# A change to a kernel

A Trainium2 kernel in Tile. Each change is traced through the code before it is run; then its result is given, and at the end why.

## The inputs

From the reference program:

~~~python
D_MODEL = 1024
BATCH = 1
SEQ = 1024
DEPTH = 1
CHUNK = 64
MIX_WIDTH = D_MODEL
POOL_WIDTH = D_MODEL // 2
POOL_GROUPS = 4
POOL_GROUP_DIM = POOL_WIDTH // POOL_GROUPS
POOL_WINDOWS = (2, 4, 8, 16)
GDN_WIDTH = MIX_WIDTH - POOL_WIDTH
GDN_HEADS = 4
GDN_HEAD_DIM = GDN_WIDTH // GDN_HEADS
CONV_WIDTH = 4
D_FF = 4 * D_MODEL
EPS = 1e-6
IN_WIDTH = POOL_WIDTH + 4 * GDN_WIDTH + 2 * GDN_HEADS
kernel_name = "hybrid_pool_gdn_trunk"
_drawn_inputs = setup_inputs
def setup_inputs(seed: int = 0) -> dict:
    key = jax.random.key(seed)
    ks = jax.random.split(key, 16)
    nrm = jax.random.normal
    H, Dh = GDN_HEADS, GDN_HEAD_DIM
    x = nrm(ks[0], (BATCH, SEQ, D_MODEL), jnp.float32)
    norm_mix = 1.0 + 0.02 * nrm(ks[1], (DEPTH, D_MODEL), jnp.float32)
    w_in = nrm(ks[2], (DEPTH, D_MODEL, IN_WIDTH), jnp.float32) * D_MODEL ** -0.5
    conv_w = nrm(ks[3], (DEPTH, CONV_WIDTH, 3 * GDN_WIDTH), jnp.float32) * CONV_WIDTH ** -0.5
    w_pool = nrm(ks[4], (DEPTH, POOL_GROUPS, POOL_GROUP_DIM, POOL_GROUP_DIM), jnp.float32) * POOL_GROUP_DIM ** -0.5
    pool_scale = 1.0 + 0.1 * nrm(ks[5], (DEPTH, POOL_WIDTH), jnp.float32)
    a_log = jnp.log(jax.random.uniform(ks[6], (DEPTH, H), jnp.float32, 1.0, 16.0))
    dt = jnp.exp(jax.random.uniform(ks[7], (DEPTH, H), jnp.float32, math.log(1e-3), math.log(1e-1)))
    dt_bias = dt + jnp.log(-jnp.expm1(-dt))
    gdn_norm = 1.0 + 0.02 * nrm(ks[8], (DEPTH, Dh), jnp.float32)
    w_out = nrm(ks[9], (DEPTH, MIX_WIDTH, D_MODEL), jnp.float32) * MIX_WIDTH ** -0.5
    norm_mlp = 1.0 + 0.02 * nrm(ks[10], (DEPTH, D_MODEL), jnp.float32)
    w_up = nrm(ks[11], (DEPTH, D_MODEL, D_FF), jnp.float32) * D_MODEL ** -0.5
    w_down = nrm(ks[12], (DEPTH, D_FF, D_MODEL), jnp.float32) * D_FF ** -0.5
    norm_final = 1.0 + 0.02 * nrm(ks[13], (D_MODEL,), jnp.float32)
    return {"x": x, "norm_mix": norm_mix, "w_in": w_in, "conv_w": conv_w, "w_pool": w_pool,
            "pool_scale": pool_scale, "a_log": a_log, "dt_bias": dt_bias, "gdn_norm": gdn_norm,
            "w_out": w_out, "norm_mlp": norm_mlp, "w_up": w_up, "w_down": w_down,
            "norm_final": norm_final}
def setup_inputs(seed=0):
    import zlib
    import numpy as np
    out = dict(_drawn_inputs(seed))
    spreads = {}
    factors = {'norm_mix': 3.284,
     'gdn_norm': 20.044,
     'norm_mlp': 11.431,
     'norm_final': 20.313,
     'pool_scale': 2.874}
    for name, (base, spread) in spreads.items():
        noise = np.random.default_rng([zlib.crc32(name.encode()), seed]).standard_normal(out[name].shape)
        drawn = base * np.exp(spread * noise) if base else spread * noise
        out[name] = __import__('jax').numpy.asarray(drawn.astype(out[name].dtype))
    for name, factor in factors.items():
        out[name] = (out[name] * factor).astype(out[name].dtype)
    return out
~~~

## The kernel

This version passes the check below. Parts that the changes do not touch are left out, as marked.

~~~python
from contextlib import ExitStack
import concourse.bass as bass
import concourse.tile as tile
from concourse import mybir
from concourse._compat import with_exitstack
F32 = mybir.dt.float32
F32R = mybir.dt.float32r
F16 = mybir.dt.float16
AF = mybir.ActivationFunctionType
ALU = mybir.AluOpType
PSUM = bass.MemoryType.PSUM
P = 128
D = 1024
S = 1024
FF = 4096
KT = D // P
NT = S // P
NH = 4
HALF = 512
CH = HALF // P
EPS = 1e-6
@with_exitstack
def hybrid_trunk(ctx, tc, x, norm_mix, w_in, conv_w, w_pool, pool_scale, a_log, dt_bias,
                 gdn_norm, w_out, norm_mlp, w_up, w_down, norm_final, out):
    nc = tc.nc
    V, A, G, T = nc.vector, nc.scalar, nc.gpsimd, nc.tensor
# ... lines 27 to 40 left out
    x2, out2 = x[0], out[0]
    w_in2, w_out2, w_up2, w_down2 = w_in[0], w_out[0], w_up[0], w_down[0]
    def opened(**kw):
        c = tc.tile_pool(**kw)
        return c, c.__enter__()
    def close(c):
        c.__exit__(None, None, None)
    const = ctx.enter_context(tc.tile_pool(name="const", bufs=1))
    ws = ctx.enter_context(tc.tile_pool(name="ws", bufs=2))
    big = ctx.enter_context(tc.tile_pool(name="big", bufs=9))
    psa = ctx.enter_context(tc.tile_pool(name="psa", bufs=2, space=PSUM))
    def acc_bank():
        return psa.tile([P, HALF], F32, name="acc", tag="acc")
    def big_tile(nm, shape, dt=F32):
        return big.tile([P] + shape, dt, name=nm, tag="big")
    xin = {}
    def load_x(i):
        xin[i] = []
        for j in range(2):
            t = big_tile("xin", [2, D])
            for e in range(2):
                r0 = (CH * i + 2 * j + e) * P
                nc.sync.dma_start(out=t[:, e, :], in_=x2[r0:r0 + P, :])
            xin[i].append(t)
    ident = const.tile([P, P], F32, name="ident")
    G.memset(ident, 1.0)
    G.affine_select(ident, ident, pattern=[[-1, P]], compare_op=ALU.is_equal, fill=0.0, base=0, channel_multiplier=1)
    mhalf = const.tile([P, 4], F32, name="mhalf")
    G.memset(mhalf, -0.5)
    gpc, gp = opened(name="gp", bufs=1, side="right")
    psgc, psg = opened(name="psg", bufs=6, space=PSUM)
    upc, upp = opened(name="up", bufs=1)
    cvc, cvp = opened(name="cv", bufs=2, side="right")
    def turned(nm, *srcs):
        n = sum(src.shape[0] for src in srcs)
        rows = cvp.tile([n, P], F32, name=f"r{nm}", tag="cy")
        r0 = 0
        for src in srcs:
            nc.sync.dma_start(out=rows[r0:r0 + src.shape[0]], in_=src)
            r0 += src.shape[0]
        return rows, const.tile([P, n], F32, name=nm)
    def turn_rows(rows, cols):
        n = cols.shape[-1]
        pc = work_bank()
        T.transpose(pc[:, :n], rows, ident[:n, :n])
        A.copy(cols, pc[:, :n])
    def work_bank():
        return psg.tile([P, HALF], F32, name="bank", tag="bank")
# ... lines 89 to 91 left out
    last = {}
    def split_w(src, shape, eng, hp=None, ht="wh", lt="wl", bufs=5, rp=None, rbufs=3):
        raw = (rp or ws).tile(shape, F32, name="raw", tag="raw", bufs=rbufs)
        last["load"] = nc.sync.dma_start(out=raw, in_=src)
        hp = hp or ws
        hi = hp.tile(shape, F32R, name=ht, tag=ht, bufs=bufs)
        lo = hp.tile(shape, F32R, name=lt, tag=lt, bufs=bufs)
        A.copy(hi, raw)
        eng.tensor_tensor(lo, raw, hi.bitcast(F32), op=ALU.subtract)
        return hi, lo
    def mm3(acc, wh, wl, mh, ml, first, last, goes_on=False):
        T.matmul(acc, wh, mh, first, False, goes_on)
        T.matmul(acc, wh, ml, False, False, goes_on)
        T.matmul(acc, wl, mh, False, last, goes_on)
    def mm3_steps(acc, wh, wl, mh, ml, first, last):
        T.matmul(acc, wh, mh, start=first, stop=False)
        yield
        T.matmul(acc, wh, ml, start=False, stop=False)
        yield
        T.matmul(acc, wl, mh, start=False, stop=last)
        yield
    def rsqrt(s):
        n = s.shape[-1]
        last["rsqrt"] = G.tensor_tensor(s, s, mhalf[:, :n], op=ALU.pow)
    def rms_rstd(src, junk, st):
        A.activation(junk, src, AF.Square, accum_out=st)
        V.tensor_scalar(st, st, 1.0 / D, EPS, op0=ALU.mult, op1=ALU.add)
        rsqrt(st)
    def rms_tokens(src, xn):
        st = ws.tile([P, 1], F32, name="st", tag="st", bufs=4)
        rms_rstd(src, xn, st)
        V.tensor_scalar(xn, src, st, None, op0=ALU.mult)
    def turn(xs, k, pt, js=range(4)):
        for j in js:
            T.transpose(pt[:, j * P:(j + 1) * P], xs[j][:, k * P:(k + 1) * P], ident)
    def weigh(pt, k, hi, lo, nw):
        A.activation(hi, pt, AF.Copy, scale=nw[:, k:k + 1])
        last["lo"] = V.scalar_tensor_tensor(lo, pt, nw[:, k:k + 1], hi, op0=ALU.mult, op1=ALU.subtract)
    def u_part(i, q):
        return [upp.tile([P, 4, HALF], F32R, name=f"u{m}{i}", tag=f"u{m}", bufs=2) for m in "hl"]
    def norm_u(i):
        xs = []
        for j in range(2):
            xn = big_tile("xn", [2, D])
            for e in range(2):
                rms_tokens(xin[i][j][:, e, :], xn[:, e, :])
                xs.append(xn[:, e, :])
# ... lines 139 to 141 left out
    banks = [acc_bank() if k < 2 else work_bank() for k in range(KT)]
    for j in range(4):
        for k in range(KT):
            turn(xs, k, banks[k], [j])
    for q in range(2):
        th, tl = u_part(0, q)
        for k in range(4):
            weigh(banks[4 * q + k], 4 * q + k, th[:, k, :], tl[:, k, :], nmix)
            u[0][0].append(th[:, k, :])
            u[0][1].append(tl[:, k, :])
    wv = w_in2.rearrange("(k p) c -> p k c", p=P)
    def in_weights(col, eng):
        return [split_w(wv[:, 2 * b:2 * b + 2, col:col + 256], [P, 2, 256], eng) for b in range(4)]
    first_weights = in_weights(512 + 512, G)
    ready = ExitStack()
    for what in ("load", "rsqrt", "lo"):
        ready.enter_context(tc.issue_after(last[what].ins))
    rows, cols = turned("cols", conv_w[0].rearrange("i (t p) -> (i t) p", p=P),
                        pool_scale[0].rearrange("(k p) -> k p", p=P), gdn_norm,
                        norm_mlp[0].rearrange("(k p) -> k p", p=P))
    pscale, gnorm, nmlp = cols[:, 48:52], const.tile([P, 1], F32, name="gnorm"), cols[:, 53:61]
    alog_b = const.tile([P, NH], F32, name="alog_b")
# ... lines 164 to 172 stand in the diff
    V.tensor_scalar(alog_b, alog_b, -1.0, None, op0=ALU.mult)
# ... lines 174 to 197 stand in the diff
        G.memset(m3[:, :, b:2 * b], -1.0)
        G.affine_select(m3, m3, pattern=[[-2 * b, nb], [0, 2 * b]], compare_op=ALU.is_ge, fill=0.0, base=0,
                        channel_multiplier=1)
# ... lines 201 to 213 stand in the diff
        flags[name] = T.now + after
    def start(g):
        strands.append([g, T.now])
    def advance():
        for st in strands:
            if isinstance(st[1], str):
                if st[1] not in flags:
                    continue
                st[1] = flags[st[1]]
            if st[1] <= T.now:
                try:
                    r = next(st[0])
                    st[1] = r if isinstance(r, str) else T.now + r
                except StopIteration:
                    strands.remove(st)
                return True
        return False
    def run(dense):
        for r in dense:
            until = T.now + (r if isinstance(r, float) else 0.0)
            while T.now < until or isinstance(r, str) and not flags.get(r, T.now + 1) <= T.now:
                if not advance():
                    T.now += 0.1
            while advance():
                pass
    def finish():
        while strands:
            if not advance():
                T.now += 0.1
# ... lines 243 to 249 stand in the diff
            T.matmul(pa[:16], wab[:, k, :], lo[k], start=False, stop=(k == KT - 1))
        abT = cvp.tile([16, HALF], F32, name="abT", tag="cy")
        A.copy(abT, pa[:16])
        yield 1.5
# ... lines 254 to 262 stand in the diff
        beta, kds, egl, eg, neg = (small(nm, keep=True) for nm in ("beta", "kds", "egl", "eg", "neg"))
        V.tensor_tensor(ga, ab[:, :, 0:4], dtb_b.unsqueeze(1).broadcast_to(sm), op=ALU.add)
        V.tensor_scalar(gs, ga, -1.0, None, op0=ALU.mult)
        V.tensor_tensor(gs, ga, gs, op=ALU.max)
        A.activation(ge, gs, AF.Exp, scale=-1.0)
        V.tensor_scalar(gu, ge, 1.0, None, op0=ALU.add)
        V.tensor_scalar(gs, gu, -1.0, None, op0=ALU.add)
        V.tensor_tensor(gs, ge, gs, op=ALU.subtract)
        V.reciprocal(gr, gu)
        V.tensor_tensor(gs, gs, gr, op=ALU.mult)
        A.activation(gu, gu, AF.Ln)
        V.tensor_tensor(gu, gu, gs, op=ALU.add)
        V.tensor_scalar(ga, ga, 0.0, None, op0=ALU.max)
        V.tensor_tensor(ga, ga, gu, op=ALU.add)
        V.tensor_tensor(ga, ga, alog_b.unsqueeze(1).broadcast_to(sm), op=ALU.mult)
        V.tensor_copy(g_hi, ga)
        V.tensor_tensor(g_lo, ga, g_hi, op=ALU.subtract)
        A.activation(ge, ab[:, :, 4:8], AF.Exp, scale=-1.0)
        V.tensor_scalar(ge, ge, 1.0, None, op0=ALU.add)
        V.reciprocal(beta, ge)
        yield 6.0
        pg = work_bank()
        n = CH * NH
        for o, w in ((0, u_r), (n, ones_r), (2 * n, upto_r)):
            for first, g in ((True, g_hi), (False, g_lo)):
                T.matmul(pg[:, o:o + n], w, g.rearrange("p c h -> p (c h)"), start=first, stop=not first)
        A.activation(kds, pg[:, 0:n].rearrange("p (c h) -> p c h", h=NH), AF.Exp)
        V.tensor_tensor(kds, kds, beta, op=ALU.mult)
        A.activation(egl, pg[:, n:2 * n].rearrange("p (c h) -> p c h", h=NH), AF.Exp)
        A.activation(eg, pg[:, 2 * n:3 * n].rearrange("p (c h) -> p c h", h=NH), AF.Exp)
        V.tensor_scalar(neg, eg, -1.0, None, op0=ALU.mult)
        res[i] = g_hi, g_lo, beta, kds, egl, eg, neg
        done(f"gates{i}", 1.5)
    def conv_silu(i, acc, t, dst):
        cr = cvp.tile([P, 3 + HALF], F32, name="cr", tag="cr")
        if i == 0:
            V.memset(cr[:, 0:3], 0.0)
        else:
            V.tensor_copy(cr[:, 0:3], chalo[:, t, :])
        A.copy(cr[:, 3:], acc)
        if i == 0:
            V.tensor_copy(chalo[:, t, :], cr[:, HALF:HALF + 3])
        cy = cvp.tile([P, HALF], F32, name="cy", tag="cy")
        tap = [cols[:, e * 12 + t:e * 12 + t + 1] for e in range(4)]
        A.activation(cy, acc, AF.Copy, scale=tap[3])
        for e in range(3):
            V.scalar_tensor_tensor(cy, cr[:, e:e + HALF], tap[e], cy, op0=ALU.mult, op1=ALU.add)
        A.activation(dst, cy, AF.Tanh, scale=0.5)
        V.scalar_tensor_tensor(dst, dst, 1.0, cy, op0=ALU.add, op1=ALU.mult)
    def pool_group(i, acc, g, dst):
        w = 2 << g
        W = 16 + HALF
        pr = cvp.tile([P, W], F32, name="pr", tag="cr")
        if i == 0:
            V.memset(pr[:, 0:16], 0.0)
        else:
            V.tensor_copy(pr[:, 0:16], phalo[:, g, :])
        A.copy(pr[:, 16:], acc)
        if i == 0:
            V.tensor_copy(phalo[:, g, :], pr[:, HALF:HALF + 16])
        cur, n = pr, 1
        while n < w:
            nxt = cvp.tile([P, W], F32, name="nxt", tag="cy")
            V.tensor_copy(nxt[:, 0:n], cur[:, 0:n])
            V.tensor_tensor(nxt[:, n:], cur[:, n:], cur[:, :W - n], op=ALU.add)
# ... lines 328 to 334 stand in the diff
            o = 32
        V.scalar_tensor_tensor(pr[:, o:], cur[:, o:], 1.0 / w, pr[:, o:], op0=ALU.mult, op1=ALU.subtract)
        wr = cvp.tile([P, P], F32, name="wr", tag="wr", bufs=1)
        nc.sync.dma_start(out=wr, in_=w_pool[0, g])
        wgh = cvp.tile([P, P], F32R, name="wgh", tag="wgh", bufs=1)
        wgl = cvp.tile([P, P], F32R, name="wgl", tag="wgl", bufs=1)
        V.tensor_copy(wgh, wr)
        V.tensor_tensor(wgl, wr, wgh, op=ALU.subtract)
        ph = cvp.tile([P, HALF], F32R, name="ph", tag="ph", bufs=1)
        pl = cvp.tile([P, HALF], F32R, name="pl", tag="pl", bufs=1)
        A.copy(ph, pr[:, 16:])
        V.tensor_tensor(pl, pr[:, 16:], ph, op=ALU.subtract)
        yield 8.0 + g
        pp = work_bank()
        mm3(pp, wgh, wgl, ph, pl, True, True)
        A.activation(dst, pp, AF.Copy, scale=pscale[:, g:g + 1])
        done(f"p{i}{g}", 1.5)
    qT, kT, vT, zT, pT = {}, {}, {}, {}, {}
    COL = {"q": (512, qT), "k": (1024, kT), "v": (1536, vT), "z": (2048, zT), "p": (0, pT)}
    def project(i, what, eng, between=None):
        c0, dst = COL[what]
        hi, lo = u[i]
        dst[i] = big_tile(f"{what}T", [NH, HALF])
        for j in range(2):
# ... lines 359 to 361 left out
            wt = first_weights if i == 0 and what == "k" and j == 0 else in_weights(col, eng)
            acc = [acc_bank(), acc_bank()]
            for q in range(2):
                if i == 1 and what == "k" and j == 0:
                    yield f"u1{q}"
                for t in range(2):
                    for k in range(4 * q, 4 * q + 4):
                        wh, wl = (m[:, k % 2, t * P:(t + 1) * P] for m in wt[k // 2])
                        yield from mm3_steps(acc[t], wh, wl, hi[k], lo[k], k == 0, k == KT - 1)
                    if q == 0:
                        continue
                    h = 2 * j + t
                    d = dst[i][:, h, :]
                    if what == "p":
                        start(pool_group(i, acc[t], h, d))
                    elif what == "z":
                        A.activation(d, acc[t], AF.Tanh, scale=0.5)
                        V.scalar_tensor_tensor(d, d, 1.0, acc[t], op0=ALU.add, op1=ALU.mult)
                    else:
                        conv_silu(i, acc[t], "qkv".index(what) * 4 + h, d)
                if i == 0 and what == "p" and j == 1:
                    done(f"u0{q}")
        done(f"{what}{i}", 6.0)
# ... lines 385 to 387 left out
    hs = [P, NH, P]
    def bc(m):
        return m.unsqueeze(1).broadcast_to(hs)
    def bcol(m):
        return m.unsqueeze(2).broadcast_to(hs)
    def flat(m):
        return m.rearrange("p h c -> p (h c)")
    def gt(nm, bufs=1, dt=F32, shape=hs, tag=None):
        return gp.tile(shape, dt, name=nm, tag=tag or nm, bufs=bufs)
    def bank():
        return work_bank().rearrange("p (h c) -> p h c", h=NH)
    def mm(acc, lhsT, rhs, start=True, stop=True):
        for h in range(NH):
            T.matmul(acc[:, h, :], lhsT[:, h, :], rhs[:, h, :], start=start, stop=stop)
    def tr(acc, src):
        for h in range(NH):
            T.transpose(acc[:, h, :], src[:, h, :], ident)
    def squares(src, acc):
        junk = gt("junk", dt=F16, shape=[P, P])
        for h in range(NH):
            A.activation(junk, src[:, h, :], AF.Square, accum_out=acc[:, h:h + 1])
    def of_half(m, c):
        return m[c // CH][:, :, (c % CH) * P:(c % CH + 1) * P]
    def prepare(c, r):
        g_hi, g_lo, beta, kds, egl, eg, neg = (m[:, c % CH, :] for m in gts[c // CH])
        rh, rl = gt("rh", dt=F32R), gt("rl", dt=F32R)
        for dst, gg in ((rh, g_hi), (rl, g_lo)):
            for h in range(NH):
                A.activation(dst[:, h, :], upto, AF.Copy, scale=gg[:, h:h + 1].bitcast(F32))
        yield 2.0 * SLACK
        pd, pk = bank(), bank()
        T.matmul(pd, u_r, flat(rh), start=True, stop=False)
        T.matmul(pd, u_r, flat(rl), start=False, stop=True)
# ... lines 421 to 423 left out
        G.tensor_tensor(dec, dec, bc(upto), op=ALU.mult)
        ds = gt("ds", tag="rh")
        G.tensor_tensor(ds, dec, bc(ident), op=ALU.subtract)
        rk = gt("rk", 2, shape=[P, NH])
        squares(pk, rk)
        V.tensor_scalar(rk, rk, 4 * EPS, None, op0=ALU.add)
        rsqrt(rk)
        kn = gt("kn")
        V.tensor_tensor(kn, pk, bcol(rk), op=ALU.mult)
        yield KHOP
        pn = bank()
        tr(pn, kn)
        knT = gt("knT", 2)
        A.copy(knT, pn)
        kd = gt("kd", 2)
        G.tensor_tensor(kd, kn, bcol(kds), op=ALU.mult)
        yield 1.2 * SLACK
        pm = bank()
        mm(pm, knT, knT)
        m = gt("m")
        for h in range(NH):
            V.scalar_tensor_tensor(m[:, h, :], pm[:, h, :], beta[:, h:h + 1], ds[:, h, :], op0=ALU.mult, op1=ALU.mult)
        m1, m2 = gt("m1", 2, F16), gt("m2", 2, F16)
        V.tensor_copy(m1, m)
        G.tensor_tensor(m2, m, m1, op=ALU.subtract)
        V.tensor_tensor(m1, m1, bc(ident_h), op=ALU.add)
# ... lines 450 to 460 left out
        at = gt("at", 2)
# ... lines 462 to 468 left out
    def invert(c, r):
# ... lines 470 to 472 left out
        V.tensor_tensor(b0, m1, bc(lev[0]), op=ALU.mult)
        V.tensor_tensor(tt, b0, bc(ident_h), op=ALU.add)
        yield 1.0 * SLACK
        pt = bank()
# ... lines 477 to 480 left out
        for l in range(1, 7):
            bl = gt("bl", 2, F16)
# ... lines 483 to 488 left out
            pt, ptt = bank(), bank()
# ... lines 490 to 498 left out
    def correct(c, r):
# ... lines 500 to 505 left out
        V.tensor_tensor(ee, bc(ident), pe, op=ALU.subtract)
        yield 1.0 * SLACK
        p1 = bank()
        mm(p1, ee, tt)
        hh = gt("hh", dt=F16)
        V.tensor_tensor(hh, p1, tt, op=ALU.add)
# ... lines 512 to 519 left out
        V.tensor_tensor(ti, p2, tt, op=ALU.add)
        v = gt("v")
        A.activation(v, pv, AF.Copy, scale=0.5)
# ... lines 523 to 525 left out
    def scan(c, r):
# ... lines 527 to 536 left out
        py = bank()
# ... lines 538 to 566 left out
        on = po if old is not None else gt("on", tag="w")
        V.tensor_tensor(on, po, bcol(so), op=ALU.mult)
        done(f"scan{c}", 1.0)
        yield 4.0 * SLACK
        pt = bank()
        tr(pt, on)
        A.activation(of_half(qT, c), pt, AF.Copy, scale=gnorm)
# ... lines 574 to 604 left out
    def second_u(xs):
        for q in range(2):
            yield f"u0{q}"
            th, tl = u_part(1, q)
            for k in range(4):
                pt = work_bank()
# ... lines 611 to 617 left out
    ht, pools = [], {}
# ... lines 619 to 632 left out
    def out_split(t):
        i, cs = t // CH, (t % CH) * P
        mh = pools["mo"].tile([P, KT, P], F32R, name="mh", tag="mh")
        ml = pools["mo"].tile([P, KT, P], F32R, name="ml", tag="ml")
        for o, src in ((0, pT), (4, qT)):
            A.copy(mh[:, o:o + 4, :], src[i][:, :, cs:cs + P])
            V.tensor_tensor(ml[:, o:o + 4, :], src[i][:, :, cs:cs + P], mh[:, o:o + 4, :], op=ALU.subtract)
        return mh, ml
    def out_proj(t, n, wt, bank, parts=None):
        mh, ml = parts or out_split(t)
        acc = bank()
        for k in range(KT):
            wh, wl = wt[k]
            yield from mm3_steps(acc, mh[:, k, :], ml[:, k, :], wh, wl, k == 0, k == KT - 1)
        hsl = ht[t][:, n * HALF:(n + 1) * HALF]
        V.tensor_tensor(hsl, acc, hsl, op=ALU.add)
    def gated(ts):
        for t in ts:
# ... lines 651 to 655 left out
    def late_cols():
        yield 4.0
        turn_rows(rows, cols)
        V.tensor_scalar(gnorm, cols[:, 52:53], 0.5, None, op0=ALU.mult)
    def conv_done():
        for g in range(NH):
            yield f"p1{g}"
        close(cvc)
        pools["moc"], pools["mo"] = opened(name="mo", bufs=2, side="right")
        start(gated(range(CH)))
    def dense():
        start(late_cols())
        yield from project(0, "k", G)
# ... lines 669 to 677 left out
        yield from project(1, "k", G)
        start(gates(1, *u[1], gts))
        yield from project(1, "q", G)
        yield from project(1, "v", G)
        yield from project(1, "p", G)
        yield from project(1, "z", G, conv_done)
        yield "g0"
        parts = out_split(0)
        wt[0] = wout_weights(0, range(4))
        close(upc)
        pools["woc"], pools["wo"] = opened(name="wo", bufs=2)
        wt[0] += wout_weights(0, range(4, KT))
        load_h(0)
        for n in range(2):
            if n:
                wt[1] = wout_weights(1, range(KT))
            for t in range(CH):
                if not n:
                    yield f"g{t}"
                yield from out_proj(t, n, wt[n], acc_bank, parts)
                parts = None
        load_h(1)
        start(gated(range(CH, NT - 1)))
        for t in range(CH, NT - 1):
            yield f"g{t}"
            yield from out_proj(t, 1, wt[1], acc_bank)
    def norm_v(i, j):
        xn = big_tile("xn2", [2, D])
        for e in range(2):
            rms_tokens(ht[CH * i + 2 * j + e], xn[:, e, :])
# ... lines 708 to 712 left out
    close(pools["moc"])
    close(gpc)
    pools["moc"], pools["mo"] = opened(name="mo2", bufs=2)
    parts = out_split(NT - 1)
    TH, TL = {}, {}
    u2c, u2p = opened(name="u2", bufs=1, side="right", reuse_waits="tile")
    ub = [P, 4, HALF]
    for i in (1, 2):
        TH[i], TL[i] = (u2p.tile(ub, F32R, name=f"t{m}{i}") for m in "hl")
    R = {21: u2p.tile(ub, F32, name="r21", tag="r21"), 11: big_tile("r11", [4, HALF])}
    w2c, w2p = opened(name="w2", bufs=4, side="right", reuse_waits="tile")
    def whole(g):
        for _ in g:
            pass
    def turn_first(xs):
        for k in range(KT):
            pt = acc_bank() if k < 2 else work_bank()
            turn(xs, k, pt)
            i, j = (1, k) if k < 4 else (2, k - 4)
            weigh(pt, k, TH[i][:, j, :], TL[i][:, j, :], nmlp)
            A.activation(R[11 if k < 4 else 21][:, j, :], pt, AF.Copy, scale=nmlp[:, k:k + 1])
    turn_first(xs)
    whole(out_proj(NT - 1, 1, wt[1], acc_bank, parts))
    wt[0] = [split_w(wov[:, k, :HALF], [P, HALF], V, *((w2p, "w2h", "w2l", 4, w2p, 6) if k >= 4 else (None, "wh", "wl", 5)))
             for k in range(KT)]
    whole(out_proj(4, 0, wt[0], work_bank))
    whole(out_proj(5, 0, wt[0], work_bank))
    ys = norm_v(1, 0)
    whole(out_proj(6, 0, wt[0], work_bank))
    whole(out_proj(7, 0, wt[0], work_bank))
    ys += norm_v(1, 1)
    close(pools["moc"])
# ... lines 745 to 778 stand in the diff
        A.copy(hi, src)
        V.tensor_tensor(lo, src, hi.bitcast(F32), op=ALU.subtract)
        return hi, lo
    raws, tmp, made2 = {}, {}, set()
    def up_load(p):
        raws[p] = big_tile("wu", [KT, 256])
        nc.sync.dma_start(out=raws[p], in_=wuv[:, :, p * 256:(p + 1) * 256])
    def up_ready(p, i):
        r = raws[p]
        a11, a12, a21, a22 = r[:, :4, :P], r[:, 4:, :P], r[:, :4, P:], r[:, 4:, P:]
        if i == 1:
            G.tensor_tensor(a21, a21, a22, op=ALU.add)
        if i == 6:
            G.tensor_tensor(a11, a21, a11, op=ALU.subtract)
        src = {1: a11, 2: a12, 3: a12, 4: a22, 5: a21, 6: a11, 7: a11}[i]
        if i == 7:
            G.tensor_tensor(a11, a22, a11, op=ALU.subtract)
        out = split(src, [P, 4, P], ws, "wh", "wl", 5)
        made2.add((p, i))
# ... lines 798 to 807 stand in the diff
            m[{1: "a", 6: "b", 5: "c"}[i]] = work_bank()
        acc = m[{1: "a", 2: "a", 6: "b", 7: "b", 4: "b", 5: "c", 3: "c"}[i]]
        for j in range(4):
# ... lines 811 to 835 stand in the diff
        order += [(p, i) for i in (1, 6, 2, 7, 5, 4, 3)]
    LEAD = 2
    first = {}
    for n, e in enumerate(order):
        if e != "turn" and e[0] not in first:
            first[e[0]] = n
    ready = {}
    todo = [e for e in order if e != "turn"]
    loaded = done_n = 0
    def get_ready(upto):
        nonlocal done_n, loaded
        while done_n < min(upto, len(todo)):
            p, i = todo[done_n]
            while loaded <= min(p + 1, NPAIR - 1):
                up_load(loaded)
                loaded += 1
            ready[(p, i)] = up_ready(p, i)
            done_n += 1
    used = 0
    for e in order:
        if e == "turn":
            turn_second(ys)
            continue
        get_ready(used + 1 + LEAD)
        up_product(*e, ready.pop(e))
        used += 1
# ... lines 862 to 965 stand in the diff
_OUTS = [((1, 1024, 1024), 'float32')]
def kernel(**inputs):
    import numpy as _np
    import concourse.bacc as _bacc
    import concourse.tile as _tile
    from concourse import mybir as _mybir
    from concourse.bass_utils import run_bass_kernel_spmd as _run
    nc = _bacc.Bacc("TRN2", target_bir_lowering=False, num_devices=1)
    arrays, args = {}, []
    for name in _INS:
        a = _np.ascontiguousarray(inputs[name])
        arrays[f"in_{name}_dram"] = a
        args.append(nc.dram_tensor(f"in_{name}_dram", a.shape, _mybir.dt.from_np(a.dtype), kind="ExternalInput").ap())
    for i, (shape, dtype) in enumerate(_OUTS):
        dt = _mybir.dt.from_np(_np.dtype(dtype))
        args.append(nc.dram_tensor(f"out_{i}_dram", shape, dt, kind="ExternalOutput").ap())
    with _tile.TileContext(nc, schedule_with_timeline_sim=True) as tc:
# ... lines 983 to 986 left out
~~~

## The check

Each version is built for the chip and then run in the instruction-level simulator with its race detector on. The run must end, and the outputs must be finite and agree with the reference within bounds. A version can fail by a data race, a semaphore race, a deadlock, NaN or inf, wrong values, a read of memory that it has not written, or a refusal by the build. The simulator fills memory that was never written with NaN and refuses most reads of bytes that still belong to an earlier tile. Tile gives a tile its slot at its first write; tiles of one tag take their slots in the order in which the code first writes them, while other ready work may be reordered; a deadlock over slots is found when the kernel is built. The race detector takes semaphore waits and drains, with what follows from them, as order. Queue order serves between TensorE's matmuls and transposes, except in the row-tile case below; on another engine it does not order a compute instruction's write after an earlier compute instruction's read, whatever the distance. It also counts as data races, when nothing orders them, two engines on one PSUM bank and 32-partition quadrant, reads included; two matmuls from different row tiles of one tiling mode into one bank and quadrant; and two Pool instructions in which different Q7 cores both read or both write the same 16 partitions, the cores being counted from each operand's start partition. A wait on an engine's compute instruction covers its earlier compute instructions. Most reads of SBUF or PSUM bytes last written under another tensor's name are refused, padding included.

## Change 1, to the kernel above

~~~diff
--- before.py
+++ after.py
@@ -164,9 +164,9 @@
     dtb_b = const.tile([P, NH], F32, name="dtb_b")
     nc.sync.dma_start(out=alog_b, in_=a_log.broadcast_to([P, NH]))
     nc.sync.dma_start(out=dtb_b, in_=dt_bias.broadcast_to([P, NH]))
-    wab_r = const.tile([P, KT, 8], F32, name="wab_r")
+    wab_r = gp.tile([P, KT, 8], F32, name="wab_r")
     nc.sync.dma_start(out=wab_r, in_=w_in2[:, 2560:2568].rearrange("(k p) c -> p k c", p=P))
-    wab = const.tile([P, KT, 16], F32R, name="wab")
+    wab = gp.tile([P, KT, 16], F32R, name="wab")
     V.tensor_copy(wab[:, :, 0:8], wab_r)
     V.tensor_tensor(wab[:, :, 8:16], wab_r, wab[:, :, 0:8], op=ALU.subtract)
     A.activation(alog_b, alog_b, AF.Exp)
@@ -174,24 +174,24 @@
     low_t = cvp.tile([P, P], F32, name="low_t", tag="cy")
     G.memset(low_t, 1.0)
     G.affine_select(low_t, low_t, pattern=[[-1, P]], compare_op=ALU.is_gt, fill=0.0, base=0, channel_multiplier=1)
-    u_r = const.tile([P, P], F32R, name="u_r")
+    u_r = gp.tile([P, P], F32R, name="u_r")
     V.tensor_copy(u_r, low_t)
     ones_f = cvp.tile([P, P], F32, name="ones_f", tag="cy")
     G.memset(ones_f, 1.0)
-    ones_r = const.tile([P, P], F32R, name="ones_r")
+    ones_r = gp.tile([P, P], F32R, name="ones_r")
     V.tensor_copy(ones_r, ones_f)
-    ones_c = const.tile([P, 1], F32, name="ones_c")
+    ones_c = gp.tile([P, 1], F32, name="ones_c")
     G.memset(ones_c, 1.0)
-    ident_h = const.tile([P, P], F16, name="ident_h")
+    ident_h = gp.tile([P, P], F16, name="ident_h")
     V.tensor_copy(ident_h, ident)
-    upto = const.tile([P, P], F32, name="upto")
+    upto = gp.tile([P, P], F32, name="upto")
     V.tensor_tensor(upto, ones_f, low_t, op=ALU.subtract)
-    upto_r = const.tile([P, P], F32R, name="upto_r")
+    upto_r = gp.tile([P, P], F32R, name="upto_r")
     V.tensor_copy(upto_r, upto)
     lev = []
     for l in range(7):
         b = 1 << l
-        m = const.tile([P, P], F16, name=f"lev{l}")
+        m = gp.tile([P, P], F16, name=f"lev{l}")
         nb = P // (2 * b)
         m3 = m.rearrange("p (n q) -> p n q", q=2 * b)
         G.memset(m3[:, :, 0:b], 0.0)
@@ -201,13 +201,13 @@
         G.affine_select(m3, m3, pattern=[[2 * b, nb], [0, 2 * b]], compare_op=ALU.is_gt, fill=0.0, base=b,
                         channel_multiplier=-1)
         lev.append(m)
-    cnt_i = const.tile([P, 16], mybir.dt.int32, name="cnt_i")
+    cnt_i = gp.tile([P, 16], mybir.dt.int32, name="cnt_i")
     G.iota(cnt_i, pattern=[[1, 16]], base=1, channel_multiplier=0)
-    rcnt = const.tile([P, 16], F32, name="rcnt")
+    rcnt = gp.tile([P, 16], F32, name="rcnt")
     V.tensor_copy(rcnt, cnt_i)
     V.reciprocal(rcnt, rcnt)
-    chalo = const.tile([P, 12, 3], F32, name="chalo")
-    phalo = const.tile([P, NH, 16], F32, name="phalo")
+    chalo = gp.tile([P, 12, 3], F32, name="chalo")
+    phalo = gp.tile([P, NH, 16], F32, name="phalo")
     ready.close()
     flags, strands = {}, []
     def done(name, after=0.0):
@@ -243,7 +243,7 @@
     sm = [P, CH, NH]
     def gates(i, hi, lo, res):
         def small(nm, dt=F32, keep=False):
-            return const.tile(sm, dt, name=f"{nm}{i}" if keep else nm, tag=f"{nm}{i}" if keep else nm)
+            return gp.tile(sm, dt, name=f"{nm}{i}" if keep else nm, tag=f"{nm}{i}" if keep else nm)
         pa = work_bank()
         for k in range(KT):
             T.matmul(pa[:16], wab[:, k, :], hi[k], start=(k == 0), stop=False)
@@ -254,9 +254,9 @@
         pa = work_bank()
         for c in range(CH):
             T.transpose(pa[:, c * 16:(c + 1) * 16], abT[:, c * P:(c + 1) * P], ident[:16, :16])
-        ab2 = const.tile([P, CH, 16], F32, name="ab2", tag="ab2")
+        ab2 = gp.tile([P, CH, 16], F32, name="ab2", tag="ab2")
         A.copy(ab2, pa[:, :CH * 16].rearrange("p (c e) -> p c e", e=16))
-        ab = const.tile([P, CH, 8], F32, name="ab", tag="ab")
+        ab = gp.tile([P, CH, 8], F32, name="ab", tag="ab")
         V.tensor_tensor(ab, ab2[:, :, 0:8], ab2[:, :, 8:16], op=ALU.add)
         ga, gr, ge, gu, gs = small("ga"), small("gr"), small("ge"), small("gu"), small("gs")
         g_hi, g_lo = small("g_hi", F32R, True), small("g_lo", F32R, True)
@@ -328,7 +328,7 @@
             cur, n = nxt, 2 * n
         o = 16
         if i == 0:
-            hd = const.tile([P, 16], F32, name="hd", tag="gr")
+            hd = gp.tile([P, 16], F32, name="hd", tag="gr")
             V.tensor_scalar(hd, rcnt, 1.0 / w, None, op0=ALU.max)
             V.tensor_tensor(hd, hd, cur[:, 16:32], op=ALU.mult)
             V.tensor_tensor(pr[:, 16:32], hd, pr[:, 16:32], op=ALU.subtract)
@@ -745,34 +745,38 @@
     close(pools["woc"])
     close(w2c)
     u3c, u3p = opened(name="u3", bufs=1, side="right", reuse_waits="tile")
-    u3 = lambda nm, dt: u3p.tile(ub, dt, name=nm, tag="u3", bufs=7)
-    R[12], R[22], R[2] = (u3(f"r{n}", F32) for n in (12, 22, 2))
-    cpc, cp = opened(name="cp", bufs=2, reuse_waits="tile")
+    u3 = lambda nm, dt: u3p.tile(ub, dt, name=nm, tag="u3", bufs=6)
+    R[12], R[2] = (u3(f"r{n}", F32) for n in (12, 2))
+    cpc, cp = opened(name="cp", bufs=9, reuse_waits="tile")
     hdp = ctx.enter_context(tc.tile_pool(name="hd", bufs=1, space=bass.MemoryType.DRAM))
-    NPAIR, BQ = FF // 256, 4
-    NB = NPAIR // BQ
-    hd = [hdp.tile([P, 4, BQ, HALF], F32, name=f"hd{b}") for b in range(NB)]
-    H11, H12, H21, H22 = range(4)
+    NPAIR = FF // 256
+    NS = NPAIR // 2
+    hd = [{i: hdp.tile([P, 2, HALF], F32, name=f"hd{s}_{i}") for i in range(1, 8)} for s in range(NS)]
     wuv = w_up2.rearrange("(k p) f -> p k f", p=P)
+    def c_tile(nm):
+        return cp.tile([P, HALF], F32, name=nm, tag="c")
     def turn_second(ys):
+        R[22] = [c_tile("r22") for _ in range(4)]
+        def block(r, j):
+            return R[22][j] if r == 22 else R[r][:, j, :]
         for k in range(KT):
             pt = acc_bank() if k < 2 else work_bank()
             turn(ys, k, pt)
             j = k % 4
-            A.activation(R[12 if k < 4 else 22][:, j, :], pt, AF.Copy, scale=nmlp[:, k:k + 1])
+            A.activation(block(12 if k < 4 else 22, j), pt, AF.Copy, scale=nmlp[:, k:k + 1])
             if k < 4:
                 V.tensor_tensor(R[11][:, j, :], R[12][:, j, :], R[11][:, j, :], op=ALU.subtract)
             else:
-                V.tensor_tensor(R[2][:, j, :], R[22][:, j, :], R[11][:, j, :], op=ALU.subtract)
-                G.tensor_tensor(R[12][:, j, :], R[22][:, j, :], R[12][:, j, :], op=ALU.subtract)
+                V.tensor_tensor(R[2][:, j, :], R[22][j], R[11][:, j, :], op=ALU.subtract)
+                G.tensor_tensor(R[12][:, j, :], R[22][j], R[12][:, j, :], op=ALU.subtract)
                 G.tensor_tensor(R[21][:, j, :], R[21][:, j, :], R[2][:, j, :], op=ALU.subtract)
         for i, r in ((6, 2), (7, 12), (5, 11), (4, 21), (3, 22)):
             TH[i] = (big_tile(f"th{i}", [4, HALF], F32R) if i in (5, 4) else
                      u2p.tile(ub, F32R, name="th3", tag="r21") if i == 3 else u3(f"th{i}", F32R))
             TL[i] = big_tile("tl3", [4, HALF], F32R) if i == 3 else u3(f"tl{i}", F32R)
             for j in range(4):
-                A.copy(TH[i][:, j, :], R[r][:, j, :])
-                V.tensor_tensor(TL[i][:, j, :], R[r][:, j, :], TH[i][:, j, :].bitcast(F32), op=ALU.subtract)
+                A.copy(TH[i][:, j, :], block(r, j))
+                V.tensor_tensor(TL[i][:, j, :], block(r, j), TH[i][:, j, :].bitcast(F32), op=ALU.subtract)
     def split(src, shape, hp, ht, lt, bufs):
         hi = hp.tile(shape, F32R, name=ht, tag=ht, bufs=bufs)
         lo = hp.tile(shape, F32R, name=lt, tag=lt, bufs=bufs)
@@ -798,10 +802,23 @@
         if i in (2, 6) and {(p, 2), (p, 6)} <= made2:
             G.tensor_tensor(a12, a12, a11, op=ALU.subtract)
         return out
-    def hidden(p, c, src, dst):
+    def keep(p, i, t):
+        nc.sync.dma_start(out=hd[p // 2][i][:, p % 2, :], in_=t)
+    def hidden(src, dst):
         A.activation(dst, src, AF.Relu)
         A.activation(dst, dst, AF.Square)
-        nc.sync.dma_start(out=hd[p // BQ][:, c, p % BQ, :], in_=dst)
+    def combine(p):
+        m = tmp.pop(p)
+        h11, h21, h22, h12 = m["h11"], m["p1"], m["u3"], m["u2"]
+        s1, s2, s4 = c_tile("s1"), c_tile("s2"), c_tile("s4")
+        V.tensor_tensor(s1, h12, h22, op=ALU.add)
+        keep(p, 5, s1)
+        V.tensor_tensor(s2, s1, h11, op=ALU.subtract)
+        keep(p, 6, s2)
+        V.tensor_tensor(h12, h11, h12, op=ALU.subtract)
+        keep(p, 7, h12)
+        V.tensor_tensor(s4, h21, s2, op=ALU.subtract)
+        keep(p, 3, s4)
     def up_product(p, i, w):
         m = tmp.setdefault(p, {})
         if i in (1, 6, 5):
@@ -811,25 +828,30 @@
             mm3(acc, w[0][:, j, :], w[1][:, j, :], TH[i][:, j, :], TL[i][:, j, :], i in (1, 6, 5) and j == 0, j == 3,
                 i not in (1, 6, 5))
         if i == 1:
-            m["p1"] = cp.tile([P, HALF], F32, name="p1", tag="c")
+            m["p1"] = c_tile("p1")
             A.copy(m["p1"], acc)
         elif i == 2:
-            hidden(p, H11, acc, cp.tile([P, HALF], F32, name="h11", tag="c"))
+            m["h11"] = c_tile("h11")
+            hidden(acc, m["h11"])
+            keep(p, 1, m["h11"])
         elif i == 6:
             m["u2"] = ws.tile([P, HALF], F32, name="u2", tag="raw", bufs=3)
             V.tensor_tensor(m["u2"], acc, m["p1"], op=ALU.add)
         elif i == 7:
-            m["u3"] = ws.tile([P, HALF], F32, name="u3", tag="raw", bufs=3)
+            m["u3"] = c_tile("u3") if p == 1 else ws.tile([P, HALF], F32, name="u3", tag="raw", bufs=3)
             V.tensor_tensor(m["u3"], acc, m["p1"], op=ALU.add)
         elif i == 5:
             V.tensor_tensor(m["u3"], acc, m["u3"], op=ALU.add)
-            hidden(p, H22, m["u3"], m["u3"])
+            hidden(m["u3"], m["u3"])
+            keep(p, 4, m["u3"])
         elif i == 4:
             V.tensor_tensor(m["p1"], acc, m["p1"], op=ALU.add)
-            hidden(p, H21, m["p1"], m["p1"])
+            hidden(m["p1"], m["p1"])
+            keep(p, 2, m["p1"])
         else:
             V.tensor_tensor(m["u2"], acc, m["u2"], op=ALU.add)
-            hidden(p, H12, m["u2"], m["u2"])
+            hidden(m["u2"], m["u2"])
+            combine(p)
     order = [(0, 1), (1, 1), (0, 2), (1, 2), "turn"]
     order += [(0, 6), (1, 6), (0, 7), (1, 7), (0, 5), (1, 5), (0, 4), (1, 4), (0, 3), (1, 3)]
     for p in range(2, NPAIR):
@@ -862,104 +884,103 @@
     close(cpc)
     close(u3c)
     close(u2c)
-    abc, abp = opened(name="ab", bufs=8, side="right", reuse_waits="tile")
-    spc, sp = opened(name="sp", bufs=2, side="right", reuse_waits="tile")
-    nfc, nf = opened(name="nf", bufs=1, reuse_waits="tile")
+    wrc, wr = opened(name="wr", bufs=4, side="right", reuse_waits="tile")
+    xrc, xr = opened(name="xr", bufs=4, side="right", reuse_waits="tile")
+    nfc, nf = opened(name="nf", bufs=1, side="right", reuse_waits="tile")
+    spc, sp = opened(name="sp", bufs=3, side="right", reuse_waits="tile")
+    w2c, w2 = opened(name="wr2", bufs=4, reuse_waits="tile")
+    pair2 = [P, 2, HALF]
     nfin = nf.tile([P, D], F32, name="nfin")
-    nc.sync.dma_start(out=nfin, in_=norm_final.rearrange("(o n) -> o n", o=1).broadcast_to([P, D]))
-    n_ab = 0
-    def block_tile(nm):
-        nonlocal n_ab
-        n_ab += 1
-        if (n_ab - 1) % 13 < 5:
-            return big_tile(nm, [BQ, HALF])
-        return abp.tile(ub, F32, name=nm, tag="ab")
-    blocks = {}
-    def block_load(b, which):
-        bl = blocks.setdefault(b, {})
-        wdv = w_down2[b * BQ * 256:(b + 1) * BQ * 256].rearrange("(q e p) n -> e p q n", q=BQ, e=2)
-        for nm in which:
-            t = bl[nm] = block_tile(nm)
-            if nm[0] == "a":
-                src = hd[b][:, {"a11": H11, "a12": H21, "a21": H12, "a22": H22}[nm]]
-            else:
-                e, n = int(nm[1]) - 1, int(nm[2]) - 1
-                src = wdv[e][:, :, n * HALF:(n + 1) * HALF]
-            nc.sync.dma_start(out=t, in_=src)
-    def sums(b, s, what):
-        r = {k: v[:, 2 * s:2 * s + 2, :] for k, v in blocks[b].items()}
-        for o, x, y, op in what:
-            G.tensor_tensor(r[o], r[x], r[y], op=getattr(ALU, op))
-    SUMS = {2: [("a21", "a21", "a22", "add"), ("b12", "b12", "b11", "subtract")],
-            5: [("a11", "a21", "a11", "subtract"), ("b12", "b22", "b12", "subtract")],
-            6: [("a12", "a12", "a11", "subtract")],
-            3: [("a11", "a22", "a11", "subtract"), ("b11", "b12", "b11", "subtract")],
-            7: [("b21", "b21", "b12", "subtract")]}
-    OPS = {1: ("a11", "b11"), 2: ("a12", "b21"), 3: ("a12", "b22"), 4: ("a22", "b21"), 5: ("a21", "b12"),
-           6: ("a11", "b12"), 7: ("a11", "b11")}
-    def down_ready(b, i, s):
-        r = blocks[b]
-        ops = [r[nm][:, 2 * s:2 * s + 2, :] for nm in OPS[i]]
-        if b == 0 and i == 1:
-            parts = [[split(o[:, q, :], [P, HALF], ws, "wh", "wl", 5) for o in ops] for q in range(2)]
-            out = [(*parts[q][0], *parts[q][1]) for q in range(2)]
-        else:
-            (sh, sl), (th, tl) = (split(o, [P, 2, HALF], sp, f"{m}h", f"{m}l", 2) for o, m in zip(ops, "st"))
-            out = [(sh[:, q, :], sl[:, q, :], th[:, q, :], tl[:, q, :]) for q in range(2)]
-        sums(b, s, SUMS.get(i, ()))
-        return out
+    wdv = w_down2.rearrange("(s q e p) n -> s e p q n", s=NS, q=2, e=2)
+    LOADS = {1: (11,), 2: (21,), 6: (22,), 5: (12, 11), 7: (22, 12), 3: (22,), 4: (21,)}
+    kept, raw_x, raw_w = [], {}, {}
+    def down_load(i, s):
+        w = raw_w[(i, s)] = []
+        for n, blk in enumerate(LOADS[i]):
+            t = (wr if n == 0 else w2).tile(pair2, F32, name="w", tag="w")
+            e, c = blk // 10 - 1, blk % 10 - 1
+            nc.sync.dma_start(out=t, in_=wdv[s][e][:, :, c * HALF:(c + 1) * HALF])
+            w.append(t)
+        x = raw_x[(i, s)] = xr.tile(pair2, F32, name="x", tag="x")
+        nc.sync.dma_start(out=x, in_=hd[s][i])
+    def down_ready(i, s):
+        x, w = raw_x.pop((i, s)), raw_w.pop((i, s))
+        t = w[0]
+        if i == 5:
+            if s % 2 == 0:
+                kept.append(big_tile("kept", [4, HALF]))
+            t = kept[s // 2][:, 2 * (s % 2):2 * (s % 2) + 2, :]
+            V.tensor_tensor(t, w[0], w[1], op=ALU.subtract)
+        elif i == 6:
+            t = kept[s // 2][:, 2 * (s % 2):2 * (s % 2) + 2, :]
+            V.tensor_tensor(t, w[0], t, op=ALU.subtract)
+        elif i == 7:
+            V.tensor_tensor(t, w[0], w[1], op=ALU.subtract)
+        elif i == 4:
+            V.tensor_tensor(t, w[0], kept[s // 2][:, 2 * (s % 2):2 * (s % 2) + 2, :], op=ALU.subtract)
+        if (i, s) == (1, 0):
+            parts = [[split(o[:, q, :], [P, HALF], ws, "wh", "wl", 5) for o in (x, t)] for q in range(2)]
+            return [(*parts[q][0], *parts[q][1]) for q in range(2)]
+        (sh, sl), (th, tl) = (split(o, pair2, sp, f"{m}h", f"{m}l", 3) for o, m in ((x, "s"), (t, "t")))
+        return [(sh[:, q, :], sl[:, q, :], th[:, q, :], tl[:, q, :]) for q in range(2)]
     TARGET = {1: (0, 0), 6: (0, 1), 7: (1, 1), 4: (1, 0), 2: (0, 0), 5: (1, 1), 3: (0, 1)}
     chains = {}
-    def down_product(b, i, s, ops):
-        if s == 0 and i in (1, 2, 5):
-            for t in range(4):
-                bank = acc_bank() if i != 1 and t < 2 else work_bank()
-                chains[("a" if i == 1 else "b", t)] = bank
-        for t in range(4):
-            acc = chains[("a" if i in (1, 6, 7, 4) else "b", t)]
-            ts = slice(t * P, (t + 1) * P)
-            for q in range(2):
-                sh, sl, th, tl = ops[q]
-                mm3(acc, sh[:, ts], sl[:, ts], th, tl, i in (1, 2, 5) and s == 0 and q == 0, s == 1 and q == 1,
-                    i not in (1, 2, 5))
-            if s == 1:
-                m, n = TARGET[i]
-                hsl = ht[CH * m + t][:, n * HALF:(n + 1) * HALF]
-                V.tensor_tensor(hsl, acc, hsl, op=ALU.add)
-                if b == NB - 1 and i in (3, 7, 4):
-                    final(CH * m + t, [0, 1] if i == 3 else [1] if i == 7 else [0], i != 7)
-    outs = {}
+    def down_sums(i, t, sets, first, last):
+        acc = chains[("a" if i in (1, 6, 7, 4) else "b", t)]
+        ts = slice(t * P, (t + 1) * P)
+        units = [u for ops in sets for u in ops]
+        for n, (sh, sl, th, tl) in enumerate(units):
+            mm3(acc, sh[:, ts], sl[:, ts], th, tl, first and i in (1, 2, 5) and n == 0, last and n == len(units) - 1,
+                i not in (1, 2, 5))
+        if last:
+            m, n = TARGET[i]
+            hsl = ht[CH * m + t][:, n * HALF:(n + 1) * HALF]
+            V.tensor_tensor(hsl, acc, hsl, op=ALU.add)
+            if i in (3, 7, 4):
+                final(CH * m + t, [0, 1] if i == 3 else [1] if i == 7 else [0], i != 7)
+    stats = {}
     def final(t, ns, last):
-        if t not in outs:
-            o = abp.tile([P, 2, D], F32, name="o", tag="ab") if t % 2 == 0 else outs[t - 1][0]
-            st = nf.tile([P, 2], F32, name="stf", tag="stf", bufs=8)
-            outs[t] = o, st
-        o, st = outs[t][0][:, t % 2, :], outs[t][1]
+        if t not in stats:
+            stats[t] = nf.tile([P, 2], F32, name="stf", tag="stf", bufs=8)
+        st = stats[t]
         for n in ns:
             sl = slice(n * HALF, (n + 1) * HALF)
-            A.activation(o[:, sl], ht[t][:, sl], AF.Square, scale=1.0 / 32, accum_out=st[:, n:n + 1])
-            (V if n and t < CH else G if t < CH or n else V).tensor_tensor(o[:, sl], ht[t][:, sl], nfin[:, sl], op=ALU.mult)
+            junk = nf.tile([P, HALF], F32, name="junk", tag="junk", bufs=2)
+            A.activation(junk, ht[t][:, sl], AF.Square, scale=1.0 / 32, accum_out=st[:, n:n + 1])
+            V.tensor_tensor(ht[t][:, sl], ht[t][:, sl], nfin[:, sl], op=ALU.mult)
         if last:
             V.scalar_tensor_tensor(st[:, 0:1], st[:, 0:1], EPS, st[:, 1:2], op0=ALU.add, op1=ALU.add)
             rsqrt(st[:, 0:1])
-            V.tensor_scalar(o[:, :HALF], o[:, :HALF], st[:, 0:1], None, op0=ALU.mult)
-            nc.sync.dma_start(out=out2[t * P:(t + 1) * P, :HALF], in_=o[:, :HALF])
-            A.activation(o[:, HALF:], o[:, HALF:], AF.Copy, scale=st[:, 0:1])
-            nc.sync.dma_start(out=out2[t * P:(t + 1) * P, HALF:], in_=o[:, HALF:])
-    FIRST, REST = ("a11", "b11", "a12", "b21", "a21"), ("a22", "b12", "b22")
-    block_load(0, FIRST + REST)
-    todo = [(b, i, s) for b in range(NB) for i in (1, 2, 5, 6, 3, 7, 4) for s in range(2)]
-    ready = [down_ready(*todo[0])]
-    for n, e in enumerate(todo):
-        if n + 1 < len(todo):
-            b, i, s = todo[n + 1]
-            if i == 6 and s == 0 and b < NB - 1:
-                block_load(b + 1, FIRST + REST)
-            ready.append(down_ready(b, i, s))
-        down_product(*e, ready.pop(0))
+            V.tensor_scalar(ht[t][:, :HALF], ht[t][:, :HALF], st[:, 0:1], None, op0=ALU.mult)
+            nc.sync.dma_start(out=out2[t * P:(t + 1) * P, :HALF], in_=ht[t][:, :HALF])
+            A.activation(ht[t][:, HALF:], ht[t][:, HALF:], AF.Copy, scale=st[:, 0:1])
+            nc.sync.dma_start(out=out2[t * P:(t + 1) * P, HALF:], in_=ht[t][:, HALF:])
+    todo = [(i, s) for i in (1, 2, 5, 6, 7, 3, 4) for s in range(NS)]
+    ready, n_loaded, n_made = {}, 0, 0
+    for n, (i, s) in enumerate(todo):
+        while n_loaded < min(n + 4, len(todo)):
+            down_load(*todo[n_loaded])
+            n_loaded += 1
+        if n == 8:
+            nc.sync.dma_start(out=nfin, in_=norm_final.rearrange("(o n) -> o n", o=1).broadcast_to([P, D]))
+        while n_made < min(n + 3, len(todo)):
+            ready[todo[n_made]] = down_ready(*todo[n_made])
+            n_made += 1
+        if s == 0 and i in (1, 2, 5):
+            for t in range(4):
+                chains[("a" if i == 1 else "b", t)] = acc_bank() if i != 1 and t < 2 else work_bank()
+        if (i, s) == (4, NS - 2):
+            continue
+        sets = [ready.pop((i, s))]
+        if (i, s) == (4, NS - 1):
+            sets.insert(0, ready.pop((i, s - 1)))
+        for t in range(4):
+            down_sums(i, t, sets, s == 0, s == NS - 1)
+    close(w2c)
+    close(spc)
     close(nfc)
-    close(spc)
-    close(abc)
+    close(xrc)
+    close(wrc)
     close(psgc)
 _INS = ['x', 'norm_mix', 'w_in', 'conv_w', 'w_pool', 'pool_scale', 'a_log', 'dt_bias', 'gdn_norm',
         'w_out', 'norm_mlp', 'w_up', 'w_down', 'norm_final']
~~~

### Trace

1. Hunks in order.
- `wab_r`, `wab`, `u_r`, `ones_r`, `ones_c`, `ident_h`, `upto`, `upto_r`, `lev*`, `cnt_i`, `rcnt`, `chalo`, `phalo`, the `small` tiles, `ab2`, `ab` and the pool-group `hd` move from `const` to `gp`.
- `u3` goes from 7 to 6 slots. `r22` becomes four `[P, HALF]` tiles of tag "c", and `cp` goes from 2 to 9 slots.
- DRAM `hd` becomes 8×7 tiles `[P, 2, HALF]`. `keep` stores and `combine` forms sums.
- `h11` lives until `combine`, and `u3` for p == 1 moves to tag "c".
- The down projection is rewritten: pools `wr`, `xr`, `nf`, `sp`, `wr2`, product order 1,2,5,6,7,3,4 over 8 sets each, and the final norm in place in `ht`.

2. Is a moved tile read after `close(gpc)`? That close stands after the dense phase. Printed readers are `gates`, `conv_silu`, `pool_group`, `prepare` and `invert`, all earlier. Later code uses `ident`, `mhalf` and `cols`/`nmlp`, which stay in `const`. `gp` is opened before the first moved write. Explicit names serve as tags: seven `lev{l}` tiles live together with bufs=1. The printed `gt` names (rh, rl, rk, kn, m, m1, v and others) do not meet the moved ones. Some `gt` lines are left out and are not guessed at.

3. `u3` slots. First writes run r12, r2, th6, tl6, th7, tl7: six. `tl5` is the seventh. r2 is last read in the loop's i = 6 round and by the G update of R[21], both earlier, so its slot frees. `tl4` takes r12's slot, last read in round 7. `th5`, `th4` and `tl3` are big tiles, and `th3` uses tag r21. No live tile is needed twice.

4. Tag "c". Before "turn": p1_0, p1_1, h11_0, h11_1. The turn adds four r22 tiles, making 8. (1,7) adds u3_1, making 9. Does `combine(0)` find room for s1, s2, s4? The r22 tiles were last read in the (3, 22) round inside `turn_second`, so four slots are free. A fixed ring would hand s1 the slot of p1_0, which s4 still reads. Slots however come from a free pool; that question is closed. Live at `combine(0)`: 5 + 3 = 8. `combine(1)` draws on slots freed by `combine(0)`, whose readers are V ops and stores already listed.

5. Tag "raw", 3 slots: u2_0, u2_1, u3_0, all alive until a `combine`. A fourth live tile would stop the build, and `c_tile("u3") if p == 1` is the line that avoids it. For p = 2, u2_2 and u3_2 take slots freed by `combine(0)`. Late pairs hold two each.

6. The values in `combine`. With s1 = h12+h22, s2 = s1−h11 and s4 = h21−s2, the old chain gave a21 = H12+H22 for 5, a11 = a21−H11 for 6, a12 = H21−a11 for 3, and a11 = H22−s2 = H11−H12 for 7. New: `keep(p, 5, s1)`, `keep(p, 6, s2)`, `keep(p, 3, s4)`, and h12 = h11−h12 for 7. Keys 1, 2, 4 hold h11, h21, h22; the old OPS used a11, a12 (H21), a22. All equal. s1 reads h12 before `V.tensor_tensor(h12, h11, h12...)`. Key 3 is last for every pair, so each name in `m` exists.

7. DRAM. Pair p writes `hd[p // 2][i][:, p % 2, :]`; p = 0, 7, 15 give s = 0, 3, 7 and q = 0, 1, 1. All seven keys are stored, so each tile is fully written. The weight row is s·512+q·256+e·128+p, which matches. Stores and reads touch the same pool tiles, so Tile places the completion wait that the Trainium skill's DMA page asks for between a write and a dependent DMA.

8. Weights. 5: b12−b11 into `kept`. 6: b22−kept, in place. 7: b22−b12. 3: b22. 4: b21−kept, with kept = b22−b12+b11. The old SUMS give the same. The in-place write at (6, s) follows both split reads of (5, s) in code, and Tile tracks the WAR. `kept` needs 4 big tiles; the old code cycled 5.

9. Down loop slots. At n = 0 loads 0..3 fill `wr` and `xr` (4 each), and ready makes 0, 1, 2. Item 0 uses ws, 4 of 5 `wh` and `wl`. At n = 20 load 23 is issued with 22 unmade, two raw live; splits 20, 21, 22 fill the three `sp` slots. At n = 53 items 53, 54, 55 are live. n = 54 is (4, 6) and continues; n = 55 inserts it and uses two. No shortage.

10. PSUM. Chain "a" takes 4 work banks at (1, 0) and holds them. i = 2 takes 2 acc and 2 work banks: 6 work banks in all. i = 5 requests the same after product 2's last adds. start is set only for i in (1, 2, 5) at s = 0, n = 0. The PSUM page says `first_mm` clears its own whole bank, and each chain has its own bank, so no partial sum is lost. Product 6 continues with start False onto p1, as the running sums require.

11. Do targets survive the reordering? (0,0) gets 1+2, (0,1) gets 6's running sum plus 5+3, (1,1) gets 5 and 7's running sum, (1,0) gets 4's. `final` for (1,1) runs at 7, after 5's add; for m = 0 at 3, after 6. At 4 only half 0 is added, while half 1 is already multiplied by `nfin` with its square sum taken first. Nothing is added to a scaled half. `stf` has 8 slots for 8 rows. `nfin` is written at n == 8, before (7, 0) at n = 32.

12. Space in bytes. Up phase: big 73728, ws 26752, u2 40960, u3 49152, cp 18432 make 209024; printed `const` tiles add about 928, so 209952. The passing version had 202880 + 928 + about 7040 moved = 210848, which is more. Down phase: wr 16384, xr 16384, nf 8448, sp 49152, w2 16384 = 106752, plus 101408 = 208160; the old one was about 211104. Both fall below about 208 KiB and below the passing totals; unseen shared tiles cancel. While `gp` is open the sum is unchanged.

13. Pool closes: right side opens wr, xr, nf, sp and closes sp, nf, xr, wr; left closes w2. Stack order holds. Operands are SBUF F32 on V and A, and matmul operands are F32R. G receives only the small pow in the down phase. `junk` is written before any reuse, and `st` columns 0 and 1 are both written before the add.

14. Weighing: no fault was found. The riskiest place is slot supply for tag "c" around the turn, closed by free-pool allocation and the last r22 reads inside `turn_second`; next is `ws` tag "raw", closed by the p == 1 line. Left-out `gt` names and scheduling remain a small risk. The forecast is a pass.

Verdict before the run: it passes the check (chance of passing: 82 in 100).

### Result

The version passed the check. It also gave the right result on a Trainium2 chip.

## Why change 1 passed

A near version deadlocked:

~~~text
DeadlockException: Deadlock detected!
Tile th3_6049 (needed by I-6051, InstTensorCopy from kernel.py::773) is waiting for a slot of tag 'r21' of pool 'u2' (bufs=1); all of that tag's slots are held by r21_5484.
Tile tl4_6040 (needed by I-6042, InstTensorTensor from kernel.py::774) is waiting for a slot of tag 'u3' of pool 'u3' (bufs=6); all of that tag's slots are held by r22_5784, th6_6009, th7_6019, tl5_6030, tl6_6010, tl7_6020.
Tile wh_6251 (needed by I-6253, InstTensorCopy from kernel.py::778) is waiting for a slot of tag 'wh' (without tag= or offset=, a tile's tag is its name) of pool 'ws' (bufs=5); all of that tag's slots are held by wh_6135, wh_6156, wh_6177, wh_6197, wh_6220.
[cut]
~~~

From that version to this one (the hunks that bear on the fault; 2 others are left out):

~~~diff
--- before.py
+++ after.py
@@ -747,5 +747,5 @@
     u3c, u3p = opened(name="u3", bufs=1, side="right", reuse_waits="tile")
     u3 = lambda nm, dt: u3p.tile(ub, dt, name=nm, tag="u3", bufs=6)
-    R[12], R[22], R[2] = (u3(f"r{n}", F32) for n in (12, 22, 2))
+    R[12], R[2] = (u3(f"r{n}", F32) for n in (12, 2))
     cpc, cp = opened(name="cp", bufs=9, reuse_waits="tile")
     hdp = ctx.enter_context(tc.tile_pool(name="hd", bufs=1, space=bass.MemoryType.DRAM))
@@ -754,15 +754,20 @@
     hd = [{i: hdp.tile([P, 2, HALF], F32, name=f"hd{s}_{i}") for i in range(1, 8)} for s in range(NS)]
     wuv = w_up2.rearrange("(k p) f -> p k f", p=P)
+    def c_tile(nm):
+        return cp.tile([P, HALF], F32, name=nm, tag="c")
     def turn_second(ys):
+        R[22] = [c_tile("r22") for _ in range(4)]
+        def block(r, j):
+            return R[22][j] if r == 22 else R[r][:, j, :]
         for k in range(KT):
             pt = acc_bank() if k < 2 else work_bank()
             turn(ys, k, pt)
             j = k % 4
-            A.activation(R[12 if k < 4 else 22][:, j, :], pt, AF.Copy, scale=nmlp[:, k:k + 1])
+            A.activation(block(12 if k < 4 else 22, j), pt, AF.Copy, scale=nmlp[:, k:k + 1])
             if k < 4:
                 V.tensor_tensor(R[11][:, j, :], R[12][:, j, :], R[11][:, j, :], op=ALU.subtract)
             else:
-                V.tensor_tensor(R[2][:, j, :], R[22][:, j, :], R[11][:, j, :], op=ALU.subtract)
-                G.tensor_tensor(R[12][:, j, :], R[22][:, j, :], R[12][:, j, :], op=ALU.subtract)
+                V.tensor_tensor(R[2][:, j, :], R[22][j], R[11][:, j, :], op=ALU.subtract)
+                G.tensor_tensor(R[12][:, j, :], R[22][j], R[12][:, j, :], op=ALU.subtract)
                 G.tensor_tensor(R[21][:, j, :], R[21][:, j, :], R[2][:, j, :], op=ALU.subtract)
         for i, r in ((6, 2), (7, 12), (5, 11), (4, 21), (3, 22)):
@@ -771,6 +776,6 @@
             TL[i] = big_tile("tl3", [4, HALF], F32R) if i == 3 else u3(f"tl{i}", F32R)
             for j in range(4):
-                A.copy(TH[i][:, j, :], R[r][:, j, :])
-                V.tensor_tensor(TL[i][:, j, :], R[r][:, j, :], TH[i][:, j, :].bitcast(F32), op=ALU.subtract)
+                A.copy(TH[i][:, j, :], block(r, j))
+                V.tensor_tensor(TL[i][:, j, :], block(r, j), TH[i][:, j, :].bitcast(F32), op=ALU.subtract)
     def split(src, shape, hp, ht, lt, bufs):
         hi = hp.tile(shape, F32R, name=ht, tag=ht, bufs=bufs)
@@ -803,6 +808,4 @@
         A.activation(dst, src, AF.Relu)
         A.activation(dst, dst, AF.Square)
-    def c_tile(nm):
-        return cp.tile([P, HALF], F32, name=nm, tag="c")
     def combine(p):
         m = tmp.pop(p)
~~~

The tightest place is tag `u3` inside `turn_second`, cut to `bufs=6`. Left there are `r12`, `r2`, `th6`, `tl6`, `th7`, `tl7`, `tl5` and `tl4`: eight tiles. The source loop `((6, 2), (7, 12), (5, 11), (4, 21), (3, 22))` last reads `r2` in its first round and `r12` in its second, so `tl5` and `tl4` find those two slots and six tiles remain live.

The near version also kept `r22` in tag `u3`. `r22` is read until the final round, i = 3. The message shows the six slots held by `r22`, `th6`, `th7`, `tl5`, `tl6` and `tl7`, with `tl4` waiting. `th3` waits for `r21`, which round 4 must first copy and split into `tl4`. `r22` cannot be released until `th3` exists, so the wait closes on itself. The message gives these holders; the code gives the order of reads.

`R[22] = [c_tile("r22") for _ in range(4)]` breaks the cycle. Tag `c` has nine slots: four hold `p1` and `h11` of pairs 0 and 1, and four hold `r22`. The ninth is enough for `u3` of pair 1. `combine(0)` comes after the last `r22` read and needs 5 + 3 = 8.

The trace in hindsight. The forecast was right. Step 3 decided it, by counting six first writes and naming the slots that `tl5` and `tl4` inherit; step 4 covers the new home of `r22`. One sentence of step 13 is false as written: in the down phase `V.tensor_tensor(hsl, acc, hsl, op=ALU.add)` reads `acc` from PSUM, and the splits write F32R, so not every V and A operand is SBUF F32; this does no harm, since VectorE may take one tensor input from PSUM. The byte totals of step 12 recount to 209024, 209952, 210848 and 208160, and step 9's slot counts hold. Step 14 ranks tag "c" as riskiest, while the near run broke on tag `u3`, which step 3 had already closed. The pass settles the `gt` names of step 2, which rest on left-out lines, and the room for four `kept` tiles in step 8, since where `ht` lives is also left out. The chip run, reported separately, gave the right result.

To carry over. When a pool tag loses a slot, list its tiles in first-write order with each one's last reader, and check that no tile read only in the last round holds a slot an earlier round still needs.
